# A change to a kernel

A Trainium2 kernel in Tile. Each change is traced through the code before it is run; then its result is given, and at the end why.

## The inputs

From the reference program:

~~~python
D_MODEL = 4096
BATCH = 1
SEQ = 256
DEPTH = 1
GRID_W = 64
CTX_LEN = 256
EXPAND = 2
MIX_W = EXPAND * D_MODEL
LRU_W = MIX_W // 2
POOL_W = MIX_W - LRU_W
LRU_HEADS = 16
LRU_HEAD_DIM = LRU_W // LRU_HEADS
CONV_W = 4
CONV_LEFT = 1
LRU_C = 8.0
POOL_WINDOWS = (2, 4, 8, 16)
POOL_GROUPS = len(POOL_WINDOWS)
POOL_GROUP_DIM = POOL_W // POOL_GROUPS
EPS = 1e-6
kernel_name = 'hybrid_rglru_pool_dit_block'
_drawn_inputs = setup_inputs
def setup_inputs(seed: int = 0) -> dict:
    key = jax.random.key(seed)
    ks = jax.random.split(key, 20)
    D = D_MODEL
    f32 = jnp.float32
    x = jax.random.normal(ks[0], (BATCH, SEQ, D), f32)
    c = jax.random.normal(ks[1], (BATCH, D), f32)
    ctx = jax.random.normal(ks[2], (BATCH, CTX_LEN, D), f32)
    c_ctx = jax.random.normal(ks[3], (D,), f32)
    w_ada = jax.random.normal(ks[4], (DEPTH, D, 3 * D), f32) * (0.5 * D ** -0.5)
    b_ada = 0.01 * jax.random.normal(ks[5], (DEPTH, 3 * D), f32)
    g_norm = 1.0 + 0.05 * jax.random.normal(ks[6], (DEPTH, D), f32)
    w_in = jax.random.normal(ks[7], (DEPTH, D, 2 * MIX_W), f32) * D ** -0.5
    conv_w = jax.random.normal(ks[8], (DEPTH, CONV_W, LRU_W), f32) * CONV_W ** -0.5
    conv_b = 0.01 * jax.random.normal(ks[9], (DEPTH, LRU_W), f32)
    a_target = jax.random.uniform(ks[10], (DEPTH, 2, LRU_W), f32, minval=0.9, maxval=0.999) ** (1.0 / LRU_C)
    lru_lambda = jnp.log(a_target) - jnp.log1p(-a_target)
    w_rgate = jax.random.normal(ks[11], (DEPTH, 2, LRU_HEADS, LRU_HEAD_DIM, LRU_HEAD_DIM), f32) * LRU_HEAD_DIM ** -0.5
    b_rgate = 0.01 * jax.random.normal(ks[12], (DEPTH, 2, LRU_W), f32)
    w_igate = jax.random.normal(ks[13], (DEPTH, 2, LRU_HEADS, LRU_HEAD_DIM, LRU_HEAD_DIM), f32) * LRU_HEAD_DIM ** -0.5
    b_igate = 0.01 * jax.random.normal(ks[14], (DEPTH, 2, LRU_W), f32)
    w_pool = jax.random.normal(ks[15], (DEPTH, POOL_GROUPS, POOL_GROUP_DIM, POOL_GROUP_DIM), f32) * POOL_GROUP_DIM ** -0.5
    b_pool = 0.01 * jax.random.normal(ks[16], (DEPTH, POOL_W), f32)
    pool_scale = 1.0 + 0.1 * jax.random.normal(ks[17], (DEPTH, POOL_W), f32)
    w_out = jax.random.normal(ks[18], (DEPTH, MIX_W, D), f32) * MIX_W ** -0.5
    g_final = 1.0 + 0.05 * jax.random.normal(ks[19], (D,), f32)
    return {'x': x, 'c': c, 'ctx': ctx, 'c_ctx': c_ctx, 'w_ada': w_ada, 'b_ada': b_ada,
            'g_norm': g_norm, 'w_in': w_in, 'conv_w': conv_w, 'conv_b': conv_b,
            'lru_lambda': lru_lambda, 'w_rgate': w_rgate, 'b_rgate': b_rgate,
            'w_igate': w_igate, 'b_igate': b_igate, 'w_pool': w_pool, 'b_pool': b_pool,
            'pool_scale': pool_scale, 'w_out': w_out, 'g_final': g_final}
def setup_inputs(seed=0):
    import zlib
    import numpy as np
    out = dict(_drawn_inputs(seed))
    spreads = {}
    factors = {'b_ada': 2.9,
     'g_norm': 2.701,
     'conv_b': 4.109,
     'b_rgate': 64.0,
     'b_igate': 64.0,
     'b_pool': 8.0,
     'pool_scale': 4.641}
    for name, (base, spread) in spreads.items():
        noise = np.random.default_rng([zlib.crc32(name.encode()), seed]).standard_normal(out[name].shape)
        drawn = base * np.exp(spread * noise) if base else spread * noise
        out[name] = __import__('jax').numpy.asarray(drawn.astype(out[name].dtype))
    for name, factor in factors.items():
        out[name] = (out[name] * factor).astype(out[name].dtype)
    return out
~~~

## The kernel

This version passes the check below.

~~~python
from contextlib import ExitStack
import concourse.bass as bass
import concourse.tile as tile
from concourse import mybir
from concourse._compat import with_exitstack
F32 = mybir.dt.float32
F32R = mybir.dt.float32r
AF = mybir.ActivationFunctionType
ALU = mybir.AluOpType
ADD, SUB, MUL = ALU.add, ALU.subtract, ALU.mult
P = 128
D = 4096
KT = D // P
T = 256
T2 = 2 * T
HEADS = 16
KEEP = 8
LATE_AT = 5
GATE3 = (0.03, 0.8)
PIN = 1
GATE_FROM, GATE_END = 0.9, 0.99
SPILL_Y = 12
GATE_AT = 24
OUT_N = 512
FETCH_X = 26
EPS = 1e-6
POOL_ADDS = 3
EARLY = 4
NPREP = 3
LAGS = (0, 4, 6, 8, 10)
LRU_SPAN = 91
RAWB, HIB, LOB = 9, 4, 3
LOOK = 5
LOOK_A = 4
X_STEP = 4
SHARES = (12, 4, 0, 0, 0, 0, 0, 0, 0)
CHUNKS = (2, 4, 4, 4, 4, 4, 4, 4, 2)
AHEAD = 22
AHEAD_FROM = 48 - AHEAD
SPILLS = 6
W = 1024
_VEC = {}
_n = 0
for _name, _cnt in (("b_ada", 96), ("g_norm", 32), ("conv_w", 128), ("conv_b", 32),
                    ("lam", 64), ("b_r", 64), ("b_i", 64), ("b_pool", 32),
                    ("pool_scale", 32), ("g_final", 32)):
    _VEC[_name] = (_n, _cnt)
    _n += _cnt
NVEC = _n
def spread(main, side, lo=0.0, hi=1.0):
    out, done, n = [], 0, len(main)
    a, b = lo * n, hi * n
    for i, m in enumerate(main):
        out.append(m)
        want = min(len(side), max(0, int((i + 1 - a) / (b - a) * len(side) + 1e-9)))
        while done < want:
            out.append(side[done])
            done += 1
    return out + side[done:]
@with_exitstack
def block_kernel(ctx, tc, xc, cvec, vecs, consts, w_ss, w_gate, w_xa, w_lat0, w_lat2, w_lat, w_pool, w_rec, w_out, xn, rows, out):
    nc = tc.nc
    act, dve, pe = nc.scalar, nc.vector, nc.tensor
    cpool = ctx.enter_context(tc.tile_pool(name="consts", bufs=1))
    spool = ctx.enter_context(tc.tile_pool(name="slots", bufs=62))
    tpool = ctx.enter_context(tc.tile_pool(name="temps", bufs=14))
    dram = ctx.enter_context(tc.tile_pool(name="spill", bufs=1, space=bass.MemoryType.DRAM))
    rawp = ctx.enter_context(tc.tile_pool(name="raw", bufs=RAWB))
    hip = ctx.enter_context(tc.tile_pool(name="hi", bufs=HIB))
    lop = ctx.enter_context(tc.tile_pool(name="lo", bufs=LOB))
    ps_mm = ctx.enter_context(tc.tile_pool(name="ps_mm", bufs=4, space=bass.MemoryType.PSUM))
    ps_2 = ctx.enter_context(tc.tile_pool(name="ps_2", bufs=2, space=bass.MemoryType.PSUM))
    def slot(name, dt=F32):
        return spool.tile([P, 512], dt, name=name, tag="s")
    def temp(name, dt=F32):
        return tpool.tile([P, 512], dt, name=name, tag="t")
    def mm_tile():
        return ps_mm.tile([P, 512], F32, name="mm", tag="mm")
    def wide_tile():
        return ps_2.tile([P, 1024], F32, name="wide", tag="wide")
    def load_raw(src):
        t = rawp.tile([P, W], F32, name="raw", tag="raw")[:, :src.shape[-1]]
        nc.sync.dma_start(out=t, in_=src)
        return t
    def load_w(src, eng=None):
        raw = load_raw(src)
        width = src.shape[-1]
        hi = hip.tile([P, W], F32R, name="hi", tag="hi")[:, :width]
        hi_ins.append(act.copy(out=hi, in_=raw))
        lo = lop.tile([P, W], F32R, name="lo", tag="lo")[:, :width]
        ins = (eng or dve).tensor_tensor(out=lo, in0=raw, in1=hi.bitcast(F32), op=SUB)
        lo_ins.append(ins)
        return hi, lo
    hi_ins = []
    lo_ins, used, eaten = [], [0], {}
    def run(events):
        queues = {}
        for kind, look in (("w", LOOK), ("a", LOOK_A)):
            queues[kind] = [[e for e in events if e[0] == kind], [], 0, look]
        for e in events:
            if e[0] == "s":
                e[1]()
                continue
            for kind in ("w", "a"):
                q = queues[kind]
                q[2] += e[0] == kind
                eaten[kind] = q[2]
                while len(q[1]) < min(len(q[0]), q[2] + q[3]):
                    n = q[0][len(q[1])]
                    q[1].append(load_w(n[1], n[3]) if kind == "w" else load_raw(n[1]))
            q = queues[e[0]]
            r, q[1][q[2] - 1] = q[1][q[2] - 1], None
            e[2](r)
    def W_(src, f, eng=None):
        return ("w", src, f, eng)
    def A_(src, f):
        return ("a", src, f)
    def S_(f):
        return ("s", f)
    def split(hi, lo, src):
        act.copy(out=hi, in_=src)
        dve.tensor_tensor(out=lo, in0=src, in1=hi.bitcast(F32), op=SUB)
    cst = cpool.tile([P, 276], F32, name="cst")
    nc.sync.dma_start(out=cst, in_=consts)
    ident = cst[:, 0:4]
    sel = cst[:, 4:20].rearrange("p (v m) -> p v m", v=4)
    inv_cnt = cst[:, 20:276].rearrange("p (g t) -> p g t", g=4)
    sc = temp("sc")[:, 0:2 * KT].rearrange("p (k v) -> p k v", v=2)
    nc.sync.dma_start(out=sc, in_=cvec)
    vec = cpool.tile([P, NVEC], F32, name="vec")
    ones = cpool.tile([P, P], F32, name="ones")
    nc.gpsimd.memset(ones, 1.0)
    def vcol(name, i):
        o = _VEC[name][0] + i
        return vec[:, o:o + 1]
    def vrange(name, a, b):
        o = _VEC[name][0]
        return vec[:, o + a:o + b]
    sig = temp("sig")[:, 0:2 * KT].rearrange("p (k v) -> p k v", v=2)
    act.activation(out=sig, in_=sc, func=AF.Sigmoid)
    sc6 = cpool.tile([P, KT, 6], F32, name="sc6")
    nc.gpsimd.memset(sc6, 0.0)
    dve.tensor_tensor(out=sc6[:, :, 2:4], in0=sc, in1=sig, op=MUL)
    act.activation(out=sig, in_=sig, func=AF.Sqrt)
    def rstd_of(ps, r):
        w = temp("rw")[:, 0:ps.shape[-1]]
        dve.tensor_scalar(out=ps, in0=ps, scalar1=1.0 / D, scalar2=EPS, op0=MUL, op1=ADD)
        act.activation(out=w, in_=ps, func=AF.Sqrt)
        dve.reciprocal(out=w, in_=w)
        dve.tensor_tensor(out=ps, in0=ps, in1=w, op=MUL)
        dve.tensor_tensor(out=ps, in0=ps, in1=w, op=MUL)
        dve.scalar_tensor_tensor(out=r, in0=ps, scalar=-3.0, in1=w, op0=ADD, op1=MUL)
    colA = cpool.tile([P, KT, 2], F32, name="colA")
    colB = cpool.tile([P, KT, 2], F32, name="colB")
    sums = cpool.tile([P, 2, 8], F32, name="sums")
    b1, gn = vrange("b_ada", 32, 64), vrange("g_norm", 0, 32)
    NC = len(CHUNKS)
    chunk_kt, ss_base, xa_base = [], [0], [0]
    k0 = 0
    for n in CHUNKS:
        chunk_kt.append((k0, n))
        k0 += n
        ss_base.append(ss_base[-1] + n * 8)
        xa_base.append(xa_base[-1] + n * 4)
    def take_rows(rows_ps, nv, width):
        rb = temp("rows")
        act.copy(out=rb[0:nv, :width], in_=rows_ps[0:nv, :width])
        return rb
    def to_cols(rb, nv, width, dst):
        cols = mm_tile()
        nb = width // P
        for b in range(nb):
            pe.matmul(out=cols[:, nv * b:nv * b + nv], lhsT=rb[0:nv, b * P:(b + 1) * P], rhs=ident[0:nv, 0:nv],
                      start=True, stop=True)
        dst(cols[:, 0:nv * nb].rearrange("p (b v) -> p b v", v=nv))
    def finish_mod(c, shift, scale):
        k0, n = chunk_kt[c]
        def b3(ap):
            return ap.unsqueeze(2).broadcast_to([P, n, 2])
        A, B = colA[:, k0:k0 + n, :], colB[:, k0:k0 + n, :]
        dve.tensor_tensor(out=B, in0=shift, in1=b3(vrange("b_ada", k0, k0 + n)), op=ADD)
        dve.tensor_tensor(out=A, in0=scale, in1=b3(b1[:, k0:k0 + n]), op=ADD)
        dve.tensor_tensor(out=A, in0=A, in1=b3(gn[:, k0:k0 + n]), op=MUL)
    def accumulate(raw, j, width, k, accs, nv, part, fins, first, last):
        seg = raw[:, j * width:(j + 1) * width]
        for v in range(nv):
            s = sc6[:, k, 2 + v:3 + v]
            if first:
                dve.tensor_scalar(out=accs[v][:, :width], in0=seg, scalar1=s, scalar2=None, op0=MUL)
            elif not last:
                dve.scalar_tensor_tensor(out=accs[v][:, :width], in0=seg, scalar=s, in1=accs[v][:, :width],
                                         op0=MUL, op1=ADD)
            else:
                for h in range(width // part):
                    fin = temp("fin")
                    cut = slice(h * part, (h + 1) * part)
                    dve.scalar_tensor_tensor(out=fin[:, :part], in0=seg[:, cut], scalar=s, in1=accs[v][:, cut],
                                             op0=MUL, op1=ADD)
                    fins[h, v] = fin
    def ada_units(c):
        k0, n = chunk_kt[c]
        part = n * P
        width = 2 * part
        per = W // width
        nt = KT // per
        shared = [i for i in range(nt) if (i + 1) * SHARES[c] // nt > i * SHARES[c] // nt]
        own = [i for i in range(nt) if i not in shared]
        total = len(shared) * per * 2 + (4 if own else 0)
        st = {"n": 0}
        def product(lhsT, rhs):
            if st["n"] == 0:
                st["rows"] = mm_tile()
            pe.matmul(out=st["rows"][0:4, :part], lhsT=lhsT, rhs=rhs, start=(st["n"] == 0), stop=(st["n"] == total - 1))
            st["n"] += 1
        def unit(i):
            def f(raw):
                for j in range(per):
                    k = i * per + j
                    if i in shared:
                        for h in range(2):
                            o = j * width + h * part
                            product(sc6[:, k, 2 - 2 * h:6 - 2 * h], raw[:, o:o + part])
                        continue
                    first = i == own[0] and j == 0
                    if first:
                        st["accs"] = [wide_tile(), wide_tile()]
                        st["fin"] = {}
                    accumulate(raw, j, width, k, st["accs"], 2, part, st["fin"], first, i == own[-1] and j == per - 1)
            return A_(w_ss[ss_base[c] + i], f)
        def rows():
            for m in range(4 if own else 0):
                product(sel[:, m, :], st["fin"][m // 2, m % 2][:, :part])
            st["rb"] = take_rows(st["rows"], 4, part)
        def cols():
            to_cols(st["rb"], 4, part, lambda cols: finish_mod(c, cols[:, :, 0:2], cols[:, :, 2:4]))
        return [unit(i) for i in range(nt)], S_(rows), S_(cols)
    def gate_units(grp):
        st = {}
        def unit(k):
            def f(raw):
                if k == 0:
                    st["accs"] = [wide_tile()]
                    st["fin"] = {}
                with tc.issue_after(lo_ins[min(eaten["w"] + PIN, len(lo_ins) - 1)].ins):
                    accumulate(raw, 0, W, k, st["accs"], 1, 512, st["fin"], k == 0, k == KT - 1)
            return A_(w_gate[grp, k], f)
        return [unit(k) for k in range(KT)], st
    hT = [None] * KT
    hc = [None] * KT
    def prep_h(k):
        def f():
            x = xt[k]
            if k >= CHUNKS[0]:
                with tc.issue_after(lo_ins[used[0] - 1].ins):
                    nc.gpsimd.tensor_tensor(out=x, in0=x, in1=rstd, op=MUL)
            h = mm_tile()
            for v in range(2):
                cut = slice(v * T, (v + 1) * T)
                act.activation(out=h[:, cut], in_=x[:, cut], func=AF.Identity, scale=colA[:, k, v:v + 1],
                               bias=colB[:, k, v:v + 1])
            hi, lo = temp("hhi", F32R), temp("hlo", F32R)
            split(hi, lo, h)
            hc[k] = (hi, lo)
            xt[k] = None
        return S_(f)
    def load_x(k):
        def f():
            xt[k] = slot("x")
            with tc.issue_after(hi_ins[eaten["w"]].ins):
                act.dma_start(out=xt[k], in_=xc[k])
        return S_(f)
    def keep_h(k):
        def f():
            hi, lo = hc[k]
            t = slot("hT", F32R)
            act.copy(out=t[:, 0:T], in_=hi.bitcast(F32)[:, 0:T])
            act.copy(out=t[:, T:T2], in_=lo.bitcast(F32)[:, 0:T])
            hT[k] = t
            hc[k] = None
        return S_(f)
    acc = [None] * 32
    xa_sp = [None] * (2 * KEEP) + [dram.tile([P, 512], F32, name=f"xa_sp{o}") for o in range(2 * KEEP, 32)]
    ya_sp = [dram.tile([P, 512], F32, name=f"ya_sp{h}") for h in range(HEADS)]
    def xa_units(c):
        k0, n = chunk_kt[c]
        per = W // n // P
        def unit(i):
            def f(w):
                used[0] += 1
                hi, lo = (t.rearrange("p (k m) -> p k m", k=n) for t in w)
                for j in range(per):
                    o = i * per + j
                    ps = mm_tile()
                    for k in range(n):
                        a, b = hc[k0 + k]
                        wh, wl = hi[:, k, j * P:(j + 1) * P], lo[:, k, j * P:(j + 1) * P]
                        pe.matmul(out=ps, lhsT=wh, rhs=a, start=(k == 0), stop=False)
                        pe.matmul(out=ps, lhsT=wh, rhs=b, start=False, stop=False)
                        pe.matmul(out=ps, lhsT=wl, rhs=a, start=False, stop=(k == n - 1))
                    if c == 0:
                        acc[o] = slot("acc")
                        act.copy(out=acc[o], in_=ps)
                    elif c < NC - 1 and o % 4 < POOL_ADDS:
                        part = temp("part")
                        act.copy(out=part, in_=ps)
                        nc.gpsimd.tensor_tensor(out=acc[o], in0=acc[o], in1=part, op=ADD)
                    else:
                        dve.tensor_tensor(out=acc[o], in0=ps, in1=acc[o], op=ADD)
                    if c == NC - 1 and o >= 2 * KEEP:
                        nc.sync.dma_start(out=xa_sp[o], in_=acc[o])
                        acc[o] = None
            return W_(w_xa[xa_base[c] + i], f, nc.gpsimd)
        return [unit(i) for i in range(32 // per)]
    ahead = [None] * AHEAD
    ahead_sp = [dram.tile([P, 512], F32, name=f"ahead{b}") for b in range(AHEAD)]
    def ahead_units():
        def unit(i):
            def f(w):
                used[0] += 1
                hi, lo = (t.rearrange("p (b k m) -> p b k m", b=2, k=2) for t in w)
                for b in range(2):
                    blk = 2 * i + b
                    ahead[blk] = slot("ahead")
                    for j in range(2):
                        ps = mm_tile()[:, 0:T]
                        m = slice(j * P, (j + 1) * P)
                        for k in range(2):
                            hh, hl = (t[:, 0:T] for t in hc[k])
                            pe.matmul(out=ps, lhsT=hi[:, b, k, m], rhs=hh, start=(k == 0), stop=False)
                            pe.matmul(out=ps, lhsT=hi[:, b, k, m], rhs=hl, start=False, stop=False)
                            pe.matmul(out=ps, lhsT=lo[:, b, k, m], rhs=hh, start=False, stop=(k == 1))
                        act.copy(out=ahead[blk][:, j * T:(j + 1) * T], in_=ps)
            return W_(w_lat0[i], f, nc.gpsimd)
        return [unit(i) for i in range(AHEAD // 2)]
    def spill_ahead(blk):
        def f():
            with tc.issue_after(hi_ins[eaten["w"]].ins):
                act.dma_start(out=ahead_sp[blk], in_=ahead[blk])
            ahead[blk] = None
        return S_(f)
    s_neg = cpool.tile([P, 64], F32, name="s_neg")
    s_half = cpool.tile([P, 64], F32, name="s_half")
    def softplus():
        lam = vrange("lam", 0, 64)
        wk = temp("spw")
        neg, ab, sp, sn, q, q2, p = (wk[:, i * 64:(i + 1) * 64] for i in range(7))
        dve.tensor_scalar(out=neg, in0=lam, scalar1=-1.0, scalar2=None, op0=MUL)
        dve.tensor_tensor(out=ab, in0=lam, in1=neg, op=ALU.max)
        act.activation(out=sp, in_=ab, func=AF.Sigmoid)
        act.activation(out=sn, in_=ab, func=AF.Sigmoid, scale=-1.0)
        dve.scalar_tensor_tensor(out=q, in0=sp, scalar=2.0, in1=sn, op0=MUL, op1=ADD)
        dve.reciprocal(out=q, in_=q)
        dve.tensor_tensor(out=q, in0=q, in1=sn, op=MUL)
        dve.tensor_tensor(out=q2, in0=q, in1=q, op=MUL)
        dve.tensor_scalar(out=p, in0=q2, scalar1=2.0 / 19, scalar2=2.0 / 17, op0=MUL, op1=ADD)
        for m in (15, 13, 11, 9, 7, 5, 3, 1):
            dve.tensor_tensor(out=p, in0=p, in1=q2, op=MUL)
            dve.tensor_scalar(out=p, in0=p, scalar1=2.0 / m, scalar2=None, op0=ADD)
        dve.tensor_tensor(out=p, in0=p, in1=q, op=MUL)
        dve.tensor_scalar(out=neg, in0=neg, scalar1=0.0, scalar2=None, op0=ALU.max)
        dve.tensor_tensor(out=p, in0=p, in1=neg, op=ADD)
        dve.tensor_scalar(out=s_neg, in0=p, scalar1=-8.0, scalar2=None, op0=MUL)
        dve.tensor_scalar(out=s_half, in0=p, scalar1=4.0, scalar2=None, op0=MUL)
    ada = [ada_units(c) for c in range(NC)] + [([],)]
    xt = []
    first = ada[0][0] + list(ada[0][1:])
    def first_unit():
        e = first.pop(0)
        if e[0] == "s":
            e[1]()
        else:
            e[2](load_raw(e[1]))
    for k in range(KT):
        t = slot("x")
        nc.sync.dma_start(out=t, in_=xc[k])
        xt.append(t if k < CHUNKS[0] + CHUNKS[1] else None)
        if k == 0:
            ssq = temp("ssq")
            act.activation(out=ssq, in_=t, func=AF.Square)
        else:
            sq = temp("sq")
            act.activation(out=sq, in_=t, func=AF.Square)
            dve.tensor_tensor(out=ssq, in0=ssq, in1=sq, op=ADD)
        if k == 1:
            nc.sync.dma_start(out=vec, in_=vecs)
            dve.tensor_scalar(out=b1, in0=b1, scalar1=1.0, scalar2=None, op0=ADD)
            dve.tensor_scalar(out=gn, in0=gn, scalar1=-0.5, scalar2=None, op0=MUL)
        if k % X_STEP == X_STEP - 1 and len(first) > 2:
            first_unit()
    stat = mm_tile()
    pe.matmul(out=stat, lhsT=ones, rhs=ssq, start=True, stop=True)
    rstd = slot("rstd")
    rstd_of(stat, stat)
    for k in range(CHUNKS[0]):
        dve.tensor_tensor(out=xt[k], in0=xt[k], in1=stat, op=MUL)
    while first:
        first_unit()
    events = [prep_h(k) for k in range(CHUNKS[0])] + [S_(lambda: act.copy(out=rstd, in_=stat))]
    early = 0
    for c in range(NC):
        main = xa_units(c)
        if c == 0:
            main = spread(main, ahead_units())
        if c == NC - 1:
            events.append(S_(softplus))
        if c + 1 < NC:
            k1, n1 = chunk_kt[c + 1]
            preps = [prep_h(k) for k in range(k1, k1 + n1)]
            au, ar, ac = ada[c + 1]
            au = au[early:]
            nxt = ada[c + 2][0]
            cut = len(nxt) // (EARLY if c > 0 else 2 * EARLY)
            lag = [nxt[cut * LAGS[i] // 10:cut * LAGS[i + 1] // 10] for i in range(4)]
            keeps = [keep_h(k) for k in range(chunk_kt[c][0], k1)]
            if c > 0:
                side = [spill_ahead(b) for b in range((c - 1) * SPILLS, min(AHEAD, c * SPILLS))]
                loads = [load_x(k) for k in range(k1, k1 + n1)]
                main = spread(main, spread(side, loads, 0.2, 1.0) if side else loads, 0.0, 0.6)
            events += spread(main, au + lag[0] + [ar] + lag[1] + [ac] + lag[2] + preps[:NPREP] + lag[3]) + keeps + preps[NPREP:]
            early = cut
        else:
            events += main + [keep_h(k) for k in range(chunk_kt[c][0], KT)]
    def lru_pieces(h):
        st = {}
        def conv(j):
            def f():
                if j == 0:
                    st["u"], st["hi"], st["lo"], st["ya"] = [], [], [], slot("ya")
                ct = 2 * h + j
                x = acc[ct]
                if x is None:
                    x = slot("xa")
                    nc.sync.dma_start(out=x, in_=xa_sp[ct])
                u = temp("u")
                act.activation(out=u, in_=x, func=AF.Identity, scale=vcol("conv_w", 32 + ct), bias=vcol("conv_b", ct))
                x3 = x.rearrange("p (s t) -> p s t", s=2)
                u3 = u.rearrange("p (s t) -> p s t", s=2)
                for tap, dst, src in ((0, slice(1, T), slice(0, T - 1)),
                                      (2, slice(0, T - 1), slice(1, T)),
                                      (3, slice(0, T - 2), slice(2, T))):
                    dve.scalar_tensor_tensor(out=u3[:, :, dst], in0=x3[:, :, src], scalar=vcol("conv_w", tap * 32 + ct),
                                             in1=u3[:, :, dst], op0=MUL, op1=ADD)
                hi, lo = temp("uhi", F32R), temp("ulo", F32R)
                split(hi, lo, u)
                st["u"].append(u)
                st["hi"].append(hi)
                st["lo"].append(lo)
            return S_(f)
        def gates(d):
            def f(w):
                wh, wl = (t.rearrange("p (g k m) -> p g k m", g=2, k=2) for t in w)
                st["ps"] = []
                for jo in range(2):
                    ps = wide_tile()
                    m = slice(jo * P, (jo + 1) * P)
                    for g in range(2):
                        o = ps[:, g * 512:(g + 1) * 512]
                        for k in range(2):
                            pe.matmul(out=o, lhsT=wh[:, g, k, m], rhs=st["hi"][k], start=(k == 0), stop=False)
                            pe.matmul(out=o, lhsT=wh[:, g, k, m], rhs=st["lo"][k], start=False, stop=False)
                            pe.matmul(out=o, lhsT=wl[:, g, k, m], rhs=st["hi"][k], start=False, stop=(k == 1))
                    st["ps"].append(ps)
            return W_(w_rec[h, d], f)
        def sigm(d, jo):
            def f():
                if jo == 0:
                    st["r"], st["i"], st["t"] = [], [], []
                ps = st["ps"][jo]
                col = d * 32 + 2 * h + jo
                r, i = temp("r"), temp("i")
                act.activation(out=r, in_=ps[:, 0:512], func=AF.Sigmoid, bias=vcol("b_r", col))
                act.activation(out=i, in_=ps[:, 512:1024], func=AF.Sigmoid, bias=vcol("b_i", col))
                dve.tensor_tensor(out=i, in0=i, in1=st["u"][jo], op=MUL)
                st["r"].append(r)
                st["i"].append(i)
            return S_(f)
        def expo(d):
            def f():
                for jo in range(2):
                    col = d * 32 + 2 * h + jo
                    t, r = temp("t"), st["r"][jo]
                    st["t"].append(t)
                    act.activation(out=t, in_=r, func=AF.Tanh, scale=s_half[:, col:col + 1])
                for jo in range(2):
                    col = d * 32 + 2 * h + jo
                    r = st["r"][jo]
                    act.activation(out=r, in_=r, func=AF.Exp, scale=s_neg[:, col:col + 1])
            return S_(f)
        def root(d):
            def f():
                for t in st["t"]:
                    act.activation(out=t, in_=t, func=AF.Sqrt)
            return S_(f)
        def scan(d, jo):
            def f():
                a, b, y = st["r"][jo], st["i"][jo], st["t"][jo]
                dst = st["ya"][:, jo * T:(jo + 1) * T]
                dve.scalar_tensor_tensor(out=y, in0=a, scalar=1.0, in1=y, op0=ADD, op1=MUL)
                dve.tensor_tensor(out=b, in0=b, in1=y, op=MUL)
                if d == 0:
                    dve.tensor_tensor_scan(out=y[:, T:T2], data0=a[:, T:T2], data1=b[:, T:T2], initial=0.0,
                                           op0=MUL, op1=ADD)
                    dve.tensor_tensor_scan(out=dst, data0=a[:, 0:T], data1=b[:, 0:T],
                                           initial=y[:, T2 - 1:T2], op0=MUL, op1=ADD)
                else:
                    dve.tensor_tensor_scan(out=y[:, ::-1], data0=a[:, ::-1], data1=b[:, ::-1], initial=0.0,
                                           op0=MUL, op1=ADD)
                    dve.tensor_tensor(out=dst, in0=dst, in1=y[:, 0:T], op=ADD)
                    if jo == 1:
                        nc.sync.dma_start(out=ya_sp[h], in_=st["ya"])
            return S_(f)
        def post(d):
            return [sigm(d, 0), sigm(d, 1), expo(d), root(d), scan(d, 0), scan(d, 1)]
        return [conv(0), conv(1)], [gates(0)] + post(0) + [gates(1)], post(1)
    def fold(ps, dst):
        tmp = temp("fold")
        act.copy(out=tmp[:, 0:T], in_=ps[:, T:T2])
        a, b = ps[:, 0:T], tmp[:, 0:T]
        if len(dst.shape) == 3:
            a = a.rearrange("p (r t) -> p r t", r=4)
            b = b.rearrange("p (r t) -> p r t", r=4)
        dve.tensor_tensor(out=dst, in0=a, in1=b, op=ADD)
    def block_units(srcs, rhs, evac, k0=0):
        st = {}
        ng = len(srcs)
        n0 = srcs[0].shape[-1] // 256
        def unit(i):
            def f(w):
                if i == 0:
                    st["ps"] = [mm_tile(), mm_tile()]
                n = n0 if i == 0 else 4
                base = k0 + (n0 + 4 * (i - 1) if i else 0)
                hi, lo = (t.rearrange("p (k m) -> p k m", k=n) for t in w)
                for j in range(2):
                    ps = st["ps"][j]
                    for k in range(n):
                        a = rhs[base + k]
                        first = i == 0 and k == 0
                        last = i == ng - 1 and k == n - 1
                        m = slice(j * P, (j + 1) * P)
                        pe.matmul(out=ps, lhsT=hi[:, k, m], rhs=a, start=first, stop=False)
                        pe.matmul(out=ps[:, 0:T], lhsT=lo[:, k, m], rhs=a[:, 0:T], start=False, stop=last)
                    if i == ng - 1:
                        evac(j, ps)
            return W_(srcs[i], f)
        return [unit(i) for i in range(ng)]
    yb = [None] * 16
    ya = [None] * 16
    pads = []
    def make_pads():
        for i in range(2):
            p = slot("pad")[:, 0:320].rearrange("p (r t) -> p r t", r=4)
            nc.gpsimd.memset(p, 0.0)
            pads.append(p)
    def pool_units(g):
        units = []
        z = [None] * 8
        win = 2 << g
        def evac_x(ct):
            def f(j, ps):
                pad = pads[j]
                mid = pad[:, :, 8:72]
                fold(ps, mid)
                cur, n, step = pad, 80, 1
                while step < win:
                    nxt = slot("pl")[:, 0:320].rearrange("p (r t) -> p r t", r=4)
                    n -= step
                    dve.tensor_tensor(out=nxt[:, :, 0:n], in0=cur[:, :, 0:n], in1=cur[:, :, step:step + n], op=ADD)
                    cur = nxt
                    step *= 2
                zf = slot("zf")[:, 0:T].rearrange("p (r t) -> p r t", r=4)
                o = 8 - win // 2
                cnt = inv_cnt[:, g:g + 1, :].broadcast_to([P, 4, 64])
                dve.tensor_tensor(out=zf, in0=cur[:, :, o:o + 64], in1=cnt, op=MUL)
                dve.tensor_tensor(out=zf, in0=zf, in1=mid, op=SUB)
                zz = slot("z", F32R)
                split(zz[:, 0:T], zz[:, T:T2], zf.rearrange("p r t -> p (r t)"))
                z[ct + j] = zz
            return f
        def evac_y(blk):
            def f(j, ps):
                ct = g * 8 + blk * 2 + j
                if j == 0:
                    yb[ct // 2] = slot("yb")
                dst = yb[ct // 2][:, j * T:(j + 1) * T]
                fold(ps, dst)
                dve.tensor_scalar(out=dst, in0=dst, scalar1=vcol("b_pool", ct), scalar2=vcol("pool_scale", ct),
                                  op0=ADD, op1=MUL)
            return f
        for blk in range(4):
            units += block_units([w_lat[g * 4 + blk, i] for i in range(8)], hT, evac_x(2 * blk))
        prods = []
        for blk in range(4):
            prods += block_units([w_pool[g, blk, i] for i in range(2)], z, evac_y(blk))
        return units, prods
    def gated_units(base, ymix, spilled):
        units = []
        early = {}
        def fetch(blk):
            def f():
                early[blk] = temp("early")
                nc.sync.dma_start(out=early[blk], in_=ahead_sp[base + blk - AHEAD_FROM])
            return S_(f)
        def evac(blk):
            def f(j, ps):
                if j == 0 and spilled is not None:
                    ymix[blk] = slot("ya2") if blk < 12 else temp("ya3")
                    nc.sync.dma_start(out=ymix[blk], in_=spilled[blk])
                v, s = temp("gv"), temp("gs")
                fold(ps, v[:, 0:T])
                if blk in early:
                    dve.tensor_tensor(out=v[:, 0:T], in0=v[:, 0:T], in1=early[blk][:, j * T:(j + 1) * T], op=ADD)
                act.activation(out=s[:, 0:T], in_=v[:, 0:T], func=AF.Sigmoid)
                dst = ymix[blk][:, j * T:(j + 1) * T]
                dve.tensor_tensor(out=v[:, 0:T], in0=v[:, 0:T], in1=s[:, 0:T], op=MUL)
                dve.tensor_tensor(out=dst, in0=dst, in1=v[:, 0:T], op=MUL)
            return f
        for blk in range(16):
            e = base + blk - AHEAD_FROM
            if e < 0:
                units += block_units([w_lat[base + blk, i] for i in range(8)], hT, evac(blk))
            else:
                srcs = [w_lat2[e]] + [w_lat[base + blk, i] for i in range(1, 8)]
                u = block_units(srcs, hT, evac(blk), 2)
                units += u[:4] + [fetch(blk)] + u[4:]
        return units
    def mixed(units, late):
        out, n = [], 0
        starts = [u for u, e in enumerate(units) if e[0] == "w"][::8]
        for u, e in enumerate(units):
            out.append(e)
            if late and u == starts[n] + LATE_AT:
                out += late[:2]
                late = late[2:]
                n += 1
        return out + late
    main, late = [], []
    for g in range(4):
        units, prods = pool_units(g)
        main += mixed(units, late)
        late = prods
    main += mixed(gated_units(16, yb, None), late) + gated_units(32, ya, ya_sp)
    rec = []
    prev = []
    for h in range(HEADS):
        conv, mid, post = lru_pieces(h)
        rec += conv + prev + mid
        prev = post
    rec += prev
    events.append(S_(make_pads))
    events += rec[:2]
    both = spread(main, rec[2:], 0.0, LRU_SPAN / 100)
    gates = [gate_units(grp) for grp in range(4)]
    events += spread(both, gates[0][0], GATE_FROM, GATE_END)
    mix = [None] * 64
    def make_mix(n):
        def f():
            src = (yb + ya)[n]
            for j in range(2):
                t = slot("mix", F32R) if n < 30 else temp("mix2", F32R)
                split(t[:, 0:T], t[:, T:T2], src[:, j * T:(j + 1) * T])
                mix[2 * n + j] = t
        return S_(f)
    ys = {}
    y_sp = [dram.tile([P, 512], F32, name=f"y_sp{b}") for b in range(SPILL_Y)]
    order = [(blk, h) for blk in range(8) for h in range(2)]
    gate_bc, gfin = {}, {}
    def fetch_x(blk):
        def f():
            cols = slice(blk * OUT_N, (blk + 1) * OUT_N)
            for h in range(2):
                ys[blk, h] = temp("y")
                nc.sync.dma_start(out=ys[blk, h], in_=xn[h, :, cols])
            gfin[blk] = temp("gf")
            nc.sync.dma_start(out=gfin[blk], in_=rows[1, blk])
        return S_(f)
    def gate_row(blk):
        def f():
            bias = temp("gb")
            nc.sync.dma_start(out=bias, in_=rows[0, blk])
            ps = mm_tile()
            pe.matmul(out=ps, lhsT=ones, rhs=gates[blk // 2][1]["fin"].pop((blk % 2, 0)), start=True, stop=True)
            dve.tensor_tensor(out=bias, in0=ps, in1=bias, op=ADD)
            gate_bc[blk] = bias
        return S_(f)
    def out_evac(blk, h, ps):
        y = ys[blk, h]
        v = temp("ov")
        dve.tensor_tensor(out=v, in0=ps, in1=gate_bc[blk], op=MUL)
        dve.tensor_tensor(out=y, in0=y, in1=v, op=ADD)
        act.activation(out=ps, in_=y, func=AF.Square, accum_out=sums[:, h, blk:blk + 1])
        if blk < 7:
            dve.tensor_tensor(out=y, in0=y, in1=gfin[blk], op=MUL)
    def spill_y(blk):
        def f():
            for h in range(2):
                n = order.index((blk, h))
                act.dma_start(out=y_sp[n], in_=ys[blk, h])
                ys[blk, h] = None
        return S_(f)
    def out_units(blk):
        st = {}
        def unit(i):
            def f(w):
                if i == 0:
                    st["ps"] = [mm_tile(), mm_tile()]
                hi, lo = (t.rearrange("p (k m) -> p k m", k=2) for t in w)
                for h in range(2):
                    ps = st["ps"][h]
                    for k in range(2):
                        m = mix[2 * i + k]
                        mh, ml = m[:, h * P:(h + 1) * P], m[:, T + h * P:T + (h + 1) * P]
                        pe.matmul(out=ps, lhsT=mh, rhs=hi[:, k], start=(i == 0 and k == 0), stop=False)
                        pe.matmul(out=ps, lhsT=mh, rhs=lo[:, k], start=False, stop=False)
                        pe.matmul(out=ps, lhsT=ml, rhs=hi[:, k], start=False, stop=(i == 31 and k == 1))
                    if i == 31:
                        out_evac(blk, h, ps)
                if blk == 7:
                    mix[2 * i] = mix[2 * i + 1] = None
            return W_(w_out[blk, i], f)
        u = [unit(i) for i in range(32)]
        if 0 < blk <= SPILL_Y // 2:
            u[4:4] = [spill_y(blk - 1)]
        return u[:GATE_AT] + [gate_row(blk)] + u[GATE_AT:FETCH_X] + [fetch_x(blk)] + u[FETCH_X:]
    def warm_sqrt():
        t = temp("warm")[:, 0:1]
        act.activation(out=t, in_=ones[:, 0:1], func=AF.Sqrt)
    events += [make_mix(n) for n in range(4)] + [S_(warm_sqrt)]
    main = spread(out_units(0), [make_mix(n) for n in range(4, 32)], 0.0, 28 / 34)
    main += [u for blk in range(1, 8) for u in out_units(blk)]
    events += spread(main, [u for grp in range(1, 4) for u in gates[grp][0]], GATE3[0], GATE3[1])
    run(events)
    for n in range(SPILL_Y):
        ys[order[n]] = slot("y")
        nc.sync.dma_start(out=ys[order[n]], in_=y_sp[n])
    tiny = temp("tiny")
    tot, w, r = (tiny[:, 2 * n:2 * n + 2] for n in range(3))
    for h in range(2):
        dve.tensor_reduce(out=tot[:, h:h + 1], in_=sums[:, h, :], axis=mybir.AxisListType.X, op=ADD)
    dve.tensor_scalar(out=tot, in0=tot, scalar1=-0.5 / D, scalar2=-0.5 * EPS, op0=MUL, op1=ADD)
    act.activation(out=w, in_=tot, func=AF.Sqrt, scale=-2.0)
    dve.reciprocal(out=w, in_=w)
    dve.tensor_tensor(out=tot, in0=tot, in1=w, op=MUL)
    dve.tensor_tensor(out=tot, in0=tot, in1=w, op=MUL)
    dve.scalar_tensor_tensor(out=r, in0=tot, scalar=1.5, in1=w, op0=ADD, op1=MUL)
    for n, (blk, h) in enumerate(order):
        y = ys[blk, h]
        if blk == 7:
            dve.scalar_tensor_tensor(out=y, in0=y, scalar=r[:, h:h + 1], in1=gfin[blk], op0=MUL, op1=MUL)
        elif n % 3 == 2:
            act.mul(out=y, in_=y, mul=r[:, h:h + 1])
        else:
            dve.tensor_scalar(out=y, in0=y, scalar1=r[:, h:h + 1], scalar2=None, op0=MUL)
        nc.sync.dma_start(out=out[h, :, blk * OUT_N:(blk + 1) * OUT_N], in_=y)
def _cols(v):
    import numpy as np
    return np.ascontiguousarray(np.asarray(v).reshape(-1, P).T)
def _tiles(w, kt, cols):
    import numpy as np
    k, n = w.shape
    return w.reshape(k // (kt * P), kt, P, n // cols, cols).transpose(3, 0, 2, 1, 4)
def layout(i):
    import numpy as np
    a = {k: np.asarray(v) for k, v in i.items()}
    x, ctx = a["x"][0], a["ctx"][0]
    xc = np.concatenate([x.T.reshape(KT, P, T), ctx.T.reshape(KT, P, T)], axis=2)
    cvec = np.stack([_cols(a["c"][0]), _cols(a["c_ctx"])], axis=2)
    vecs = np.concatenate([_cols(a["b_ada"][0]), _cols(a["g_norm"][0]), _cols(a["conv_w"][0]), _cols(a["conv_b"][0]),
                           _cols(a["lru_lambda"][0]), _cols(a["b_rgate"][0]), _cols(a["b_igate"][0]),
                           _cols(a["b_pool"][0]), _cols(a["pool_scale"][0]), _cols(a["g_final"])], axis=1)
    consts = np.zeros((P, 276), np.float32)
    for v in range(4):
        consts[v, v] = 1.0
        consts[:, 4 + 5 * v] = 1.0
    t = np.arange(64)
    for g in range(4):
        w = 2 << g
        lo = np.maximum(t - w // 2, 0)
        hi = np.minimum(t + w - 1 - w // 2, 63) + 1
        consts[:, 20 + g * 64:20 + (g + 1) * 64] = (np.float32(1.0) / (hi - lo).astype(np.float32))[None, :]
    w_ada, w_in, w_o = a["w_ada"][0], a["w_in"][0], a["w_out"][0]
    ss, xa = [], []
    k0 = 0
    for n in CHUNKS:
        c0, c1 = k0 * P, (k0 + n) * P
        wd = n * P
        s = np.stack([w_ada[:, c0:c1], w_ada[:, D + c0:D + c1]], axis=1)
        per = W // (2 * wd)
        ss.append(s.reshape(KT // per, per, P, 2 * wd).transpose(0, 2, 1, 3).reshape(-1, P, W))
        xa.append(_tiles(w_in[c0:c1, 0:D], n, W // n).reshape(-1, P, W))
        k0 += n
    w_ss = np.concatenate(ss)
    w_xa = np.concatenate(xa)
    w_gate = np.ascontiguousarray(w_ada[:, 2 * D:].reshape(KT, P, 4, W).transpose(2, 0, 1, 3))
    lat = np.empty((48, 8, P, W), np.float32)
    for n, (c0, c1) in enumerate(((D, 2 * D), (3 * D, 4 * D), (2 * D, 3 * D))):
        lat[n * 16:(n + 1) * 16] = _tiles(w_in[:, c0:c1], 4, 256).reshape(16, 8, P, W)
    ahead = lat[AHEAD_FROM:, 0].reshape(AHEAD, P, 4, 256)
    lat0 = ahead[:, :, 0:2].reshape(AHEAD // 2, 2, P, 512).transpose(0, 2, 1, 3).reshape(AHEAD // 2, P, W)
    lat2 = ahead[:, :, 2:4].reshape(AHEAD, P, 512)
    pool = np.stack([_tiles(a["w_pool"][0, g], 4, 256).reshape(4, 2, P, W) for g in range(4)])
    rec = np.stack([a["w_rgate"][0], a["w_igate"][0]], axis=2)
    rec = np.ascontiguousarray(rec.reshape(2, 16, 2, 2, P, 256).transpose(1, 0, 4, 2, 3, 5)).reshape(16, 2, P, W)
    wo = np.concatenate([w_o[D:], w_o[:D]], axis=0)
    wo = np.ascontiguousarray(_tiles(wo, 2, 512)).reshape(8, 32, P, W)
    rows = np.stack([a["b_ada"][0, 2 * D:].reshape(8, 1, 512), a["g_final"].reshape(8, 1, 512)])
    rows = np.broadcast_to(rows, (2, 8, P, 512))
    r = dict(xc=xc, cvec=cvec, vecs=vecs, consts=consts, w_ss=w_ss, w_gate=w_gate, w_xa=w_xa, w_lat0=lat0, w_lat2=lat2, w_lat=lat,
             w_pool=pool, w_rec=rec, w_out=wo, xn=x.reshape(2, P, D), rows=rows)
    return {k: np.ascontiguousarray(v) for k, v in r.items()}
def kernel(**inputs):
    import numpy as np
    import concourse.bacc as bacc
    from concourse.bass_utils import run_bass_kernel_spmd
    nc = bacc.Bacc("TRN2", target_bir_lowering=False, num_devices=1, dynamic_dma_scratch_size=1024)
    arrays, args = {}, []
    for name, a in layout(inputs).items():
        arrays["in_" + name] = a
        args.append(nc.dram_tensor("in_" + name, a.shape, mybir.dt.from_np(a.dtype), kind="ExternalInput").ap())
    out = nc.dram_tensor("out_0", (2, P, D), F32, kind="ExternalOutput").ap()
    with tile.TileContext(nc) as tc:
        block_kernel(tc, *args, out)
    r = run_bass_kernel_spmd(nc, [arrays], core_ids=[0])
    y = np.asarray(r.results[0]["out_0"])
    return np.ascontiguousarray(y).reshape(1, T, D)
~~~

## The check

Each version is built for the chip and then run in the instruction-level simulator with its race detector on. The run must end, and the outputs must be finite and agree with the reference within bounds. A version can fail by a data race, a semaphore race, a deadlock, NaN or inf, wrong values, a read of memory that it has not written, or a refusal by the build. The simulator fills memory that was never written with NaN and refuses most reads of bytes that still belong to an earlier tile. Tile gives a tile its slot at its first write; tiles of one tag take their slots in the order in which the code first writes them, while other ready work may be reordered; a deadlock over slots is found when the kernel is built.

## Change 1, to the kernel above

~~~diff
--- before.py
+++ after.py
@@ -130,6 +130,8 @@
     vec = cpool.tile([P, NVEC], F32, name="vec")
     ones = cpool.tile([P, P], F32, name="ones")
     nc.gpsimd.memset(ones, 1.0)
+    sel_r = cpool.tile([P, 4, 4], F32R, name="sel_r")
+    act.copy(out=sel_r, in_=sel)
     def vcol(name, i):
         o = _VEC[name][0] + i
         return vec[:, o:o + 1]
@@ -187,7 +189,7 @@
             s = sc6[:, k, 2 + v:3 + v]
             if first:
                 dve.tensor_scalar(out=accs[v][:, :width], in0=seg, scalar1=s, scalar2=None, op0=MUL)
-            elif not last:
+            elif not last or nv == 2:
                 dve.scalar_tensor_tensor(out=accs[v][:, :width], in0=seg, scalar=s, in1=accs[v][:, :width],
                                          op0=MUL, op1=ADD)
             else:
@@ -197,6 +199,11 @@
                     dve.scalar_tensor_tensor(out=fin[:, :part], in0=seg[:, cut], scalar=s, in1=accs[v][:, cut],
                                              op0=MUL, op1=ADD)
                     fins[h, v] = fin
+        for v in range(nv if last and nv == 2 else 0):
+            hi = hip.tile([P, W], F32R, name="fhi", tag="hi")[:, :width]
+            lo = lop.tile([P, W], F32R, name="flo", tag="lo")[:, :width]
+            split(hi, lo, accs[v][:, :width])
+            fins[v] = (hi, lo)
     def ada_units(c):
         k0, n = chunk_kt[c]
         part = n * P
@@ -205,7 +212,7 @@
         nt = KT // per
         shared = [i for i in range(nt) if (i + 1) * SHARES[c] // nt > i * SHARES[c] // nt]
         own = [i for i in range(nt) if i not in shared]
-        total = len(shared) * per * 2 + (4 if own else 0)
+        total = len(shared) * per * 2 + (8 if own else 0)
         st = {"n": 0}
         def product(lhsT, rhs):
             if st["n"] == 0:
@@ -229,7 +236,9 @@
             return A_(w_ss[ss_base[c] + i], f)
         def rows():
             for m in range(4 if own else 0):
-                product(sel[:, m, :], st["fin"][m // 2, m % 2][:, :part])
+                for t in st["fin"][m % 2]:
+                    product(sel_r[:, m, :], t[:, m // 2 * part:(m // 2 + 1) * part])
+            st["fin"] = None
             st["rb"] = take_rows(st["rows"], 4, part)
         def cols():
             to_cols(st["rb"], 4, part, lambda cols: finish_mod(c, cols[:, :, 0:2], cols[:, :, 2:4]))
~~~

### Trace

1. The hunks, in order.
- Hunk 1: new tile `sel_r` [128,4,4] F32R in `cpool`, written by `act.copy` from `sel`.
- Hunk 2: `accumulate` with `nv == 2` adds its last step into `accs[v]` (PSUM, tag "wide") and no longer writes `fin` temps.
- Hunk 3: after the last step, two pairs `fhi`/`flo` come from tags "hi" (4 slots) and "lo" (3 slots), are written by `split`, and are stored as `fins[v]`.
- Hunk 4: `total` counts 8 selector products instead of 4.
- Hunk 5: `rows` issues two F32R matmuls per `m` into `st["rows"][0:4, :part]`.

2. `sel_r`. `cst` is loaded before the copy and the copy precedes every `rows`. It takes 64 bytes per partition, and values 0 and 1 survive rounding. `act.copy` into F32R has the form of `act.copy(out=hi, in_=raw)`. Every byte is written before its first read.

3. Values and flags. For n=4, part=512 and width=1024. m=0,1 take columns 0:512 of v=0,1; m=2,3 take columns 512:1024. This is the old `[m // 2, m % 2]` mapping, and hi+lo restores the sum. There are 4×2=8 products, so `total` matches. For chunk 0: nt=16, shared=12, total=12·2·2+8=56, with `start` only at n=0. `gate_units` passes nv=1, so it keeps the `fin` branch and the new loop is `range(0)`.

4. Operand legality. `split` reads a two-bank PSUM source; the Trainium skill, Advanced Engine Details and Errata, states that trn2 can read several banks in one instruction. The subtraction has one PSUM input, `accs[v]`; `hi` is in SBUF. The new matmuls are F32R with 4 weight columns, and for chunks 0 and 1 they share a group with F32 products. On whether the build accepts that, the Trainium skill does not say. This stays open.

5. Prefetch depth of "lo". `load_w` writes one "hi" and one "lo" tile per weight. At w event q (1-based), `run` loads until `len(q[1]) = q[2] + LOOK`, so weights up to q+5 are written in code order before unit q's matmuls. That exceeds 3 slots, yet it resolves: lo of weight q+3 needs the slot of weight q, freed by unit q's matmuls. Those matmuls need only earlier tiles of the tag, and the scheduler can run them first. It is enough that the readers of the k-th tile of this tag never depend on the first write of tile k+3 or later.

6. Chunk 0. Its units run in the prologue before any `load_w`. "lo" holds flo0 and flo1, 2 of 3 slots, and `rows` frees them. No conflict arises here.

7. Where chunk 1's split falls. In the pass c=0, main has 8 `xa_units` plus 11 `ahead_units`, 19 w events. `au` has 32 units. cut=32//8=4, so the lag sizes are 1,1,1,1. side = 32+1+1+1+1+1+3+1 = 41. `spread` gives want=int((i+1)/19·41). i+1=14 gives 30 and i+1=15 gives 32, so the last `au` unit (i=31) follows w event 15. shared for SHARES=4 is i=7,15,23,31, so own[-1]=30, side item 31, also after event 15. `ar` is item 34, emitted after event 16 (want=34).

8. Order of "lo" at that point. At event 15, weights up to 20 are loaded. The tag order is lo1 … lo20, flo0, flo1, lo21. With 3 slots, flo0 needs lo18 released and flo1 needs lo19 released. Units 16 to 19 are chunk 0 weights and read `hc[0]`, `hc[1]`, which exist. Through the "lo" tag alone this closes: lo19 belongs to the last unit of pass 0, and lo20, written earlier, needs only lo17. In "hi", fhi0 needs hi17 and fhi1 needs hi18, also of pass 0.

9. The "mm" tag crosses this. In `product`, `st["rows"] = mm_tile()` is first written at unit 7 for chunk 1 and is held until `rows` ends, which takes 1 of 4 banks. Units 16 to 19 must now run before `rows` finishes. After `ar` come lag, `ac` (item 36, want=36 at event 17) and preps (items 38–40: want=38 at event 18, 41 at event 19). `to_cols` makes `cols = mm_tile()`, first written by matmuls that read `st["rb"]`, the output of `rows`. Code order is event 17, item 35, `ac`, event 18.

10. The cycle for chunk 1. Unit 18's `ps = mm_tile()` follows `cols` in the tag "mm". Tiles of one tag are first written in code order, so unit 18's first matmul waits for the first write of `cols`. That write waits on `take_rows`, which waits on the `rows` products, which read flo0 and flo1. flo0 needs a "lo" slot. When its turn comes, lo18, lo19 and lo20 hold all three, since they precede it in tag order and their readers are units 18, 19 and 20. Each of those units writes mm tiles that follow `cols`. No slot can free, so flo0 → `rows` → `cols` → unit 18 → lo18's release → flo0. Step 8's closure is therefore overturned.

11. A middle chunk, c=1. main has 16 w events (per=2) plus 6 spills and 4 loads, 26 items. `au` has 28 units, cut=8, and the lags are 3,1,2,2, so side = 28+8+2+3 = 41. The last `au` unit comes at i+1=18 (want=28), `ar` at 21 (33), `ac` at 22 (34). The split again finds five weights prefetched ahead, while `cols` comes within four main items, some of them loads. The same shape recurs, and step 10 is met earlier.

12. Does the passing code carry this cycle? There `fin` comes from `temp` (tag "t"), which the weight prefetch does not fill ahead. `rows` then never waits on a weight's release. The cycle comes from the move to tags "hi" and "lo".

13. Remaining places. `split` reads the same PSUM banks from ScalarE and VectorE, but the subtraction reads `hi`, which orders it after the copy. The removed `fin` temps lower pressure on tag "t" and take no needed wait with them. `st["fin"] = None` follows the last use.

14. Weighing. The slot cycle of step 10 holds on every schedule, since it rests on tag order and slot counts, and it is found when the kernel is built. The matmul form of step 4 could be refused earlier, at tracing of chunk 0's `rows`, but no printed rule shows that. The forecast is a deadlock over the "lo" slots at chunk 1's split.

Verdict before the run: it deadlocks (chance of passing: 10 in 100).

### Result

The version deadlocked.

~~~text
DeadlockException: Deadlock detected!
Tile wide_1312 (needed by I-1314, InstTensorScalarPtr from kernel.py::191) is waiting for a slot of tag 'wide' (without tag= or offset=, a tile's tag is its name) of pool 'ps_2' (bufs=2); all of that tag's slots are held by wide_561, wide_562.
Tile fhi_1262 (needed by I-1264, InstTensorCopy from kernel.py::121) is waiting for a slot of tag 'hi' of pool 'hi' (bufs=4); all of that tag's slots are held by fhi_1258, hi_1114, hi_1166, hi_1214.
Tile flo_1259 (needed by I-1261, InstTensorTensor from kernel.py::122) is waiting for a slot of tag 'lo' of pool 'lo' (bufs=3); all of that tag's slots are held by lo_1116, lo_1168, lo_1216.
Tile raw_1420 (needed by I-1421, InstDMACopy from kernel.py::83) is waiting for a slot of tag 'raw' (without tag= or offset=, a tile's tag is its name) of pool 'raw' (bufs=9); all of that tag's slots are held by raw_1204, raw_1208, raw_1254, raw_1266, raw_1270, raw_1310, raw_1326, raw_1368, raw_1380.
If the tiles on a line above must be live at the same time, raise bufs= for their tag or give some of them another tag.
  line 830, in kernel: with tile.TileContext(nc) as tc:
~~~

## Trying a fix

Step 10 found it: `flo_1259` finds all 3 "lo" slots held by weights `lo_1116`, `lo_1168`, `lo_1216`; `fhi_1262` then lacks a "hi" slot, and `wide_1312` waits behind the unsplit sums. The split needs tiles outside the prefetched tags; short-lived "t" halves in `rows` suffice.

~~~diff
--- before.py
+++ after.py
@@ -200,9 +200,4 @@
                                              op0=MUL, op1=ADD)
                     fins[h, v] = fin
-        for v in range(nv if last and nv == 2 else 0):
-            hi = hip.tile([P, W], F32R, name="fhi", tag="hi")[:, :width]
-            lo = lop.tile([P, W], F32R, name="flo", tag="lo")[:, :width]
-            split(hi, lo, accs[v][:, :width])
-            fins[v] = (hi, lo)
     def ada_units(c):
         k0, n = chunk_kt[c]
@@ -237,7 +232,9 @@
         def rows():
             for m in range(4 if own else 0):
-                for t in st["fin"][m % 2]:
-                    product(sel_r[:, m, :], t[:, m // 2 * part:(m // 2 + 1) * part])
-            st["fin"] = None
+                hi, lo = temp("fhi", F32R), temp("flo", F32R)
+                split(hi[:, :part], lo[:, :part], st["accs"][m % 2][:, m // 2 * part:(m // 2 + 1) * part])
+                for t in (hi, lo):
+                    product(sel_r[:, m, :], t[:, :part])
+            st["accs"] = None
             st["rb"] = take_rows(st["rows"], 4, part)
         def cols():
~~~

Tags "hi" and "lo" again hold only weights. Each selector step needs two "t" tiles beside at most eight of `hc`, within 14, and its matmuls free them. The sums now hold both "wide" slots until `rows`; about three lag units plus four prefetched ones may block, seven of 9 "raw" slots, leaving two for weights. That tighter margin, and F32R products sharing a group with F32 ones, are the remaining risks. Chance of passing: 80 in 100.

The patched version passed the check.

The run confirms that with "hi" and "lo" left to weights the order closes and the F32R selector products build and agree; the patched version was not run on a chip. The patch cures the fault. It keeps the F32R products and the sums in PSUM, but gives up the split at the last accumulation: the next chunk's first write to a "wide" slot waits for the splits in `rows`. The margin forecast for "raw" was not measured. The try's word "needs" is too strong: the message also names a larger `bufs`, which was not tried.

## Why change 1 failed

The deciding rule comes from the check's statement, not from a skill page: tiles of one tag are first written in code order. A tile that joins a tag which `run` has filled ahead beyond its slots therefore waits for weights whose units come later in the code. The message does not print the "mm" link through `cols`, so that part is recounted from the code. Before the change `rows` read `fin` from tag "t", which no lookahead fills with weights.

On a chip. The build stops while the instructions are being ordered, so no program exists and nothing reaches a chip.

The trace in hindsight. The forecast was right, and step 10 decided it by overturning step 8's provisional closure. Step 12's "never waits on a weight's release" is too wide: the `raw` tiles that feed `fin` share 9 slots with the weights' `raw` tiles, so `rows` can wait on earlier weights, though not on those whose units follow `cols`. In step 11 only one of the four main items between the split and `ac` is a load. The other three are weight units, against two for chunk 1, so the first `flo` would get a slot and only the second would close the cycle: the shape recurs, but it is not met earlier.

The doubt of step 4 is settled for this check: the patched version keeps the F32R selector matmuls, in one group with F32 products for chunks 0 and 1, and it built and gave values within bounds. Step 11's recurrence was not reached in the failing version, whose build stopped at chunk 1. The patched version splits every chunk's sums in `rows` and passed.

To carry over. When a change allocates a new tile from a tag that a lookahead fills, list the tiles ahead of it in that tag and find their readers. Then check that at most `bufs` minus one of those tiles must stay live until the new tile's first write has run. A tile counts, for example, if a reader of it makes that first write or is ordered behind it, by data, by any tag's first-write order or by `tc.issue_after`, or if it is itself held for the new tile's own consumer.
